# A change to a kernel

A Trainium2 kernel in Tile. Each change is traced through the code before it is run; then its result is given, and at the end why.

## The inputs

From the reference program:

~~~python
D_MODEL = 1024
BATCH = 1
SEQ = 512
DEPTH = 4
N_MIXERS = 3
CHUNK = 64
NORM_EPS = 1e-6
RET_HEADS = 4
RET_QK_DIM = D_MODEL // RET_HEADS
RET_V_DIM = 2 * D_MODEL // RET_HEADS
RET_IN = 2 * RET_HEADS * RET_QK_DIM + 2 * RET_HEADS * RET_V_DIM
ROPE_BASE = 10000.0
CONV_WIDTH = 31
GLA_HEADS = 4
GLA_K_DIM = D_MODEL // 2 // GLA_HEADS
GLA_V_DIM = D_MODEL // GLA_HEADS
GLA_IN = 2 * GLA_HEADS * GLA_K_DIM + 2 * GLA_HEADS * GLA_V_DIM
GLA_GATE_RANK = 16
GLA_GATE_NORMALIZER = 16.0
D_FF = 4 * D_MODEL
N_RET = (DEPTH + 2) // 3
N_CONV = (DEPTH + 1) // 3
N_GLA = DEPTH // 3
F32 = jnp.float32
kernel_name = "hybrid_retention_conformer_gla_encoder"
~~~

The reference program's inputs, by name, type and shape:

~~~text
x: float32 [1, 512, 1024]
positions: int32 [1, 512]
norm_gains: float32 [4, 4, 1024]
ret_w_in: float32 [2, 1024, 6144]
ret_decay_logit: float32 [2, 2, 4]
ret_w_out: float32 [2, 2048, 1024]
conv_w_in: float32 [1, 1024, 2048]
conv_b_in: float32 [1, 2048]
conv_w_dw: float32 [1, 31, 1024]
conv_b_dw: float32 [1, 1024]
conv_ln_gain: float32 [1, 1024]
conv_ln_bias: float32 [1, 1024]
conv_w_out: float32 [1, 1024, 1024]
conv_b_out: float32 [1, 1024]
gla_w_in: float32 [1, 1024, 3072]
gla_gate_w1: float32 [1, 2, 1024, 16]
gla_gate_w2: float32 [1, 2, 16, 512]
gla_gate_b: float32 [1, 2, 512]
gla_norm_gain: float32 [1, 256]
gla_w_out: float32 [1, 1024, 1024]
mlp_w_up: float32 [4, 1024, 4096]
mlp_w_down: float32 [4, 4096, 1024]
~~~

## The kernel

This version passes the check below. Parts that the changes do not touch are left out, as marked.

~~~python
from contextlib import ExitStack
import numpy as np
import concourse.bass as bass
import concourse.tile as tile
from concourse import mybir
from concourse._compat import with_exitstack
F32 = mybir.dt.float32
F32R = mybir.dt.float32r
I32 = mybir.dt.int32
U8 = mybir.dt.uint8
AF = mybir.ActivationFunctionType
ALU = mybir.AluOpType
# ... lines 13 to 16 left out
P = 128
T = 512
D = 1024
KD = D // P
DEPTH = 4
EPS = 1e-6
HEADS = 4
# ... lines 24 to 26 left out
HALVES = ((0, T // 2), (T // 2, T))
# ... lines 28 to 46 left out
def _pieces(n):
    from fractions import Fraction
    rest = Fraction(INV_2PI)
# ... lines 50 to 60 left out
class Panel:
    def __init__(self, hi, lo):
        self.hi, self.lo = hi, lo
        self.w = 8 * P // len(hi)
    def blk(self, i, w=P):
        t, a = divmod(i * w, self.w)
        return self.hi[t][:, a:a + w], self.lo[t][:, a:a + w]
class Stream:
    def __init__(self, K, src, ahead):
        self.K, self.src, self.ahead = K, src, ahead
        self.n = src.shape[0]
        self.ready, self.loaded, self.at = [], 0, 0
        self.aside = {}
    def ring(self):
        K = self.K
        return [[K.wp.tile([P, 8 * P], F32R, name=n, tag=n, bufs=K.wbufs)] for n in ("whi", "wlo")]
    def prep(self, parts=1):
        if self.loaded >= self.n:
            return []
        K = self.K
        nc = K.nc
        i = self.loaded
        self.loaded += 1
        raw = K.wp.tile([P, 8 * P], F32, name="wraw", tag="wraw", bufs=3)
        hi, lo = self.aside.pop(i, self.ring)()
        pan = Panel(hi, lo)
        self.ready.append(pan)
        def load(a, b):
            nc.sync.dma_start(raw[:, a:b], self.src[i][:, a:b])
        def split(a, b):
            for c in range(a, b, min(pan.w, b - a)):
                d = c + min(pan.w, b - a)
                t, o = divmod(c, pan.w)
                h, l = (x[t][:, o:o + d - c] for x in (hi, lo))
                nc.scalar.activation(h, raw[:, c:d], AF.Copy)
                nc.vector.tensor_tensor(l, raw[:, c:d], h.bitcast(F32), ALU.subtract)
        if parts == 1:
            load(0, 8 * P)
            split(0, 8 * P)
        else:
            w = 8 * P // parts
            return [(lambda a=a: load(a, a + w), lambda a=a: split(a, a + w)) for a in range(0, 8 * P, w)]
    def next(self, ahead=None):
        ahead = self.ahead if ahead is None else ahead
        while len(self.ready) < 1 + ahead and self.loaded < self.n:
            self.prep()
        self.at += 1
        return self.ready.pop(0)
    def keep(self, first, allocs):
        for i, fn in enumerate(allocs):
            self.aside[self.at + first + i] = fn
    def fill(self, n):
        while len(self.ready) < n and self.loaded < self.n:
            self.prep()
    def group(self, n, ahead=0):
        self.fill(n + ahead)
        self.at += n
        out, self.ready = self.ready[:n], self.ready[n:]
        return out
def _spare(pool, tag, bufs, w=8 * P):
    def alloc():
        return [[pool.tile([P, w], F32R, name=f"w{tag}", tag=tag, bufs=bufs) for _ in range(8 * P // w)] for _ in range(2)]
    return alloc
class Sums:
# ... lines 125 to 151 stand in the diff
        ps = K.st() if ps is None else ps
        K.nc.tensor.matmul(ps[:, a:b], lhsT=self.ones, rhs=self.acc[:, a:b], start=True, stop=True)
        return ps
class Close:
    def __init__(self, K, layer, which, nxt, late=False):
        self.K, self.layer, self.which, self.nxt, self.late = K, layer, which, nxt, late
        self.ys = [None] * KD
        self.sum = self.r = None
    def y(self, n):
        if self.ys[n] is None:
            self.ys[n] = self.K.hp.tile([P, T], F32, name="y", tag="y", bufs=KD)
        return self.ys[n]
    def first(self, n, ps):
        self.K.nc.scalar.activation(self.y(n), ps, AF.Copy)
    def add(self, n, ps, c=(0, T)):
        a, b = c
        y = self.ys[n][:, a:b]
        self.K.nc.vector.tensor_tensor(y, y, ps[:, a:b], ALU.add)
    def done(self, n, c=(0, T)):
        if self.sum is None:
            self.sum = Sums(self.K, self.K.ones[D])
        self.sum.add(self.ys[n][:, c[0]:c[1]], c)
    def half(self, c):
        K, nc = self.K, self.K.nc
        a, b = c
        if self.r is None:
            self.r = K.rp.tile([P, T], F32, name="ro", tag="ro", bufs=1)
            if self.nxt is not None:
                K.X = K.new_x()
        K.rsqrt(self.r, self.sum.mean(c), c)
        ts = {}
        with K.tc.manual_schedule(engines={DVE}):
            for k in range(KD + 2):
                if k < KD:
                    ts[k] = K.tmp()
                    nc.vector.scalar_tensor_tensor(ts[k][:, a:b], self.ys[k][:, a:b], K.gain(self.layer, self.which, k), self.r[:, a:b], ALU.mult, ALU.mult)
                if 1 <= k <= KD:
                    hk = K.h[k - 1][:, a:b]
                    nc.vector.tensor_tensor(hk, hk, ts[k - 1][:, a:b], ALU.add)
                    if self.nxt is None:
                        nc.sync.dma_start(K.out[(k - 1) * P:k * P, a:b], hk)
                    else:
                        K.split_hi(K.X[k - 1], hk, c, K.gain(*self.nxt, k - 1))
                if k >= 2 and self.nxt is not None:
                    K.split_lo(K.X[k - 2], K.h[k - 2][:, a:b], c, K.gain(*self.nxt, k - 2))
            if b == T and self.late:
                K.norm_sums()
class Kern:
# ... lines 200 to 206 left out
        self.wp = pool("wp")
        self.hp = pool("hp")
        self.tp = pool("tp")
        self.rp = pool("rp")
        self.pp = pool("pp", space=PSUM)
# ... lines 212 to 219 left out
        self.W = Stream(self, wst, 3)
# ... lines 221 to 230 left out
    def after(self, us, fn):
        self.later.append([us, fn])
    def tick(self, us):
        for e in self.later:
            e[0] -= us
        while self.later and self.later[0][0] <= 0:
            self.later.pop(0)[1]()
    def flush(self):
        while self.later:
            self.later.pop(0)[1]()
    def col(self, name, i=0):
        c = _COLS[name] + i
        return self.cst[:, c:c + 1]
    def gain(self, layer, which, i):
        return self.col("gain", (layer * 4 + which) * KD + i)
    def tmp(self):
        return self.tp.tile([P, T], F32, name="tmp", tag="tmp", bufs=4)
    def sq(self, w):
        t, a = self.sqs
        if a + w > T:
            t, a = self.tp.tile([P, T], F32, name="sq", tag="sq", bufs=2), 0
        self.sqs = t, a + w
        return t[:, a:a + w]
    def ps(self):
        return self.pp.tile([P, T], F32, name="ps", tag="ps", bufs=7)
    def st(self):
        return self.pp.tile([P, T], F32, name="st", tag="st", bufs=1)
    def pair(self, pool, tag, bufs, w=T):
        hi = pool.tile([P, w], F32R, name=f"{tag}h", tag=tag, bufs=bufs)
        lo = pool.tile([P, w], F32R, name=f"{tag}l", tag=tag, bufs=bufs)
        return hi, lo
    def split_hi(self, pr, src, c=(0, T), scale=None):
        hi = pr[0][:, c[0]:c[1]]
# ... lines 264 to 267 left out
    def split_lo(self, pr, src, c=(0, T), scale=None):
        hi, lo = pr[0][:, c[0]:c[1]].bitcast(F32), pr[1][:, c[0]:c[1]]
# ... lines 270 to 273 left out
    def split(self, pr, src, c=(0, T), scale=None):
        self.split_hi(pr, src, c, scale)
        self.split_lo(pr, src, c, scale)
    def mm3(self, out, A, B, start, stop):
        mm = self.nc.tensor.matmul
        mm(out, lhsT=A[0], rhs=B[0], start=start, stop=False)
        mm(out, lhsT=A[0], rhs=B[1], start=False, stop=False)
        mm(out, lhsT=A[1], rhs=B[0], start=False, stop=stop)
        self.tick(3 * (out.shape[-1] / 2400 + 0.0025))
# ... lines 283 to 296 left out
    def cut(self, X, c):
        return X[0][:, c[0]:c[1]], X[1][:, c[0]:c[1]]
    def new_x(self):
        return [self.pair(self.hp, "x", 2 * KD) for _ in range(KD)]
    def first_norm(self):
        nc = self.nc
        self.X = self.new_x()
        pieces = []
        with self.tc.manual_schedule(engines={ACT, DVE}):
            nc.scalar.preload_act_table_set("natural_log_exp_and_others")
            for k in range(KD):
                t = self.hp.tile([P, T], F32, name="h", tag="h", bufs=KD)
                self.h.append(t)
                if k % 2 == 0:
                    pieces += self.W.prep(2)
                nc.sync.dma_start(t, self.xT[k * P:(k + 1) * P, :])
                pieces[k][0]()
                self.split(self.X[k], t, scale=self.gain(0, 0, k))
                pieces[k][1]()
        g = DEPTH * 4 * KD
        nc.sync.dma_start(self.cst[:, g:], self.cst_src[:, g:])
    def norm_sums(self):
        self.hsum = Sums(self, self.ones[D])
        for a, b in HALVES:
            for k in range(KD):
                self.hsum.add(self.h[k][:, a:b], (a, b))
    def norm(self, us, then):
        if self.hsum is None:
            self.norm_sums()
        s, self.hsum = self.hsum, None
        self.r, self.waiting = None, []
        def finish():
            self.r = self.rp.tile([P, T], F32, name="rx", tag="rx", bufs=1)
            self.rsqrt(self.r, s.mean((0, T)))
            then()
        self.after(us, finish)
    def when(self, fn):
        if self.waiting is None:
            fn()
        else:
            self.waiting.append(fn)
    def release(self):
        fns, self.waiting = self.waiting, None
        for fn in fns:
            fn()
    def lead(self, n, evac, then=None, us=11.0):
        pan = self.W.group(n)
        pss = [self.ps() for _ in range(n)]
        for c in HALVES:
            for k in range(KD):
                for i in range(n):
                    self.mm3(pss[i][:, c[0]:c[1]], pan[i].blk(k), self.cut(self.X[k], c), k == 0, k == KD - 1)
            self.flush()
        self.W.fill(self.wbufs - n)
        def rest():
            for i in range(n):
                evac(i, pss[i], (0, T))
            self.release()
            if then is not None:
                self.after(2.5, then)
        self.norm(us, rest)
    def proj(self, X=None, ks=KD):
        X = self.X if X is None else X
        p = self.W.next()
        ps = self.ps()
        for k in range(ks):
# ... lines 363 to 369 stand in the diff
                K = len(group[0][1])
                for k in range(K):
                    for ps, (blocks, X, _) in zip(pss, group):
                        self.mm3(ps[:, c[0]:c[1]], blocks[k], self.cut(X[k], c), k == 0, k == K - 1)
# ... lines 374 to 380 stand in the diff
        with self.tc.tile_pool(name="mlp", bufs=1) as mp:
            self.W.keep(FB * 2 * KD - 4, [_spare(mp, "w", 8)] * 4)
            for b in range(FB):
                act = [self.pair(mp, "act", 2 * KD) for _ in range(KD)]
                def up(n, ps, c):
                    lo, hi = c
                    t = self.tmp()
                    nc.vector.scalar_tensor_tensor(t[:, lo:hi], ps[:, lo:hi], 0.0, self.r[:, lo:hi], ALU.max, ALU.mult)
                    nc.scalar.activation(t[:, lo:hi], t[:, lo:hi], AF.Square)
                    self.split(act[n], t[:, lo:hi], c)
                n0 = 0
# ... lines 392 to 394 left out
                for n in range(n0, KD):
                    ps = self.proj()
                    self.when(lambda n=n, ps=ps: up(n, ps, (0, T)))
                def down(n, ps, c):
                    if b == 0:
                        close.first(n, ps)
                    else:
                        close.add(n, ps, c)
                n1 = KD - 4 if b == FB - 1 else KD
                for n in range(n1):
                    down(n, self.proj(act), (0, T))
                    if b == FB - 1:
                        close.done(n)
                if n1 < KD:
                    pan = self.W.group(4, 4)
                    self.trail([([pan[i].blk(k) for k in range(KD)], act, n1 + i) for i in range(4)], down, close)
    def angles(self, pool, tag, bufs, cos, sin):
# ... lines 412 to 417 left out
        nc.vector.tensor_scalar(ang, ang, self.col("inv_freq"), None, ALU.mult)
        ahi = new("ahi", F32R)
        alo = new("alo")
        nc.scalar.activation(ahi, ang, AF.Copy)
        nc.vector.tensor_tensor(alo, ang, ahi.bitcast(F32), ALU.subtract)
        acc, k, f = new("acc"), new("k"), new("f")
        def wrap(dst, src):
            nc.vector.tensor_scalar(k, src, MAGIC, None, ALU.add)
            nc.vector.tensor_scalar(k, k, MAGIC, None, ALU.subtract)
            nc.vector.tensor_tensor(dst, src, k, ALU.subtract)
# ... lines 428 to 430 left out
        for part, nbig, nall in ((ahi.bitcast(F32), 3, 5), (alo, 2, 4)):
            for i in range(nall):
                if i < nbig:
                    po.tensor_scalar(k, part, TURN[i], MAGIC, ALU.mult, ALU.add)
                    po.tensor_scalar(k, k, 1.0, -MAGIC, ALU.mult, ALU.add)
                    po.tensor_scalar(f, part, TURN[i], 0.0, ALU.mult, ALU.add)
# ... lines 437 to 454 left out
    def retention(self, layer, j, close):
        nc = self.nc
        with self.tc.tile_pool(name="ret", bufs=1) as rp:
# ... lines 458 to 470 left out
            rcol = rp.tile([P, HEADS], F32, name="rcol")
# ... lines 472 to 481 left out
            def values(h):
                pan = self.W.group(4)
                v = []
                pss = [self.ps() for _ in range(4)]
                start = layer == 0 and h == 0
                def rest():
                    for t in range(4):
                        v.append(self.pair(rp, "v", 8))
                        self.split(v[t], pss[t], scale=rcol[:, t:t + 1])
# ... lines 491 to 524 left out
            def gates():
                g = []
                for f in range(4):
                    ps = self.proj()
                    g.append(rp.tile([P, T], F32, name="o", tag="o", bufs=4))
                    nc.vector.tensor_tensor(g[f], ps, self.r, ALU.mult)
                    nc.scalar.activation(g[f], g[f], AF.Silu)
                return g
            def gated(o):
                og = []
                for f in range(4):
                    ps = self.proj()
                    t = self.tmp()
                    nc.vector.tensor_tensor(t, ps, self.r, ALU.mult)
                    nc.scalar.activation(t, t, AF.Silu)
                    nc.vector.tensor_tensor(o[f], o[f], t, ALU.mult)
                    og.append(self.pair(rp, "po", 8))
                    self.split(og[f], o[f])
                return og
# ... lines 544 to 552 left out
            def decay(h):
                if h == 0:
                    log_decays()
                E = rp.tile([P, EW], F32, name="E", tag="E", bufs=1)
# ... lines 557 to 560 left out
            def scores(q, k, E):
                ps4 = []
                for s in range(4):
                    ps = self.ps()
                    for i in range(2):
                        self.mm3(ps, self.cut(k[i], (s * P, (s + 1) * P)), q[i], i == 0, i == 1)
                    ps4.append(ps)
                pr = []
                for s in range(4):
                    t = self.tmp()
                    o = 384 - s * P
                    nc.vector.scalar_tensor_tensor(t, ps4[s], 1.0 / 16.0, E[:, o:o + T], ALU.mult, ALU.mult)
                    p = self.pair(rp, "po", 8)
                    self.split(p, t)
                    pr.append(p)
                return pr
            def attend(v, pr, g=None):
                pss = [self.ps() for _ in range(4)]
                for s in range(4):
                    for f in range(4):
                        self.mm3(pss[f], self.cut(v[s], (f * P, (f + 1) * P)), pr[s], s == 0, s == 3)
                s2 = Sums(self, self.ones[512])
                o = []
                for f in range(4):
                    s2.add(pss[f], (0, T))
                    if g is None:
                        o.append(rp.tile([P, T], F32, name="o", tag="o", bufs=4))
                        nc.scalar.activation(o[f], pss[f], AF.Copy)
                    else:
                        o.append(g[f])
                        nc.vector.tensor_tensor(o[f], pss[f], g[f], ALU.mult)
                og = []
                def finish():
                    ro = self.rp.tile([P, T], F32, name="ro", tag="ro", bufs=1)
                    self.rsqrt(ro, s2.mean((0, T)))
                    for f in range(4):
                        nc.vector.tensor_tensor(o[f], o[f], ro, ALU.mult)
                        if g is not None:
                            og.append(self.pair(rp, "po", 8))
                            self.split(og[f], o[f])
                self.after(3.0, finish)
                return o if g is None else og
            def project(h, og):
                for m in range(4):
                    p = self.W.next()
                    for i in range(2):
                        ps = self.ps()
                        for k in range(4):
                            self.mm3(ps, p.blk(4 * i + k), og[k], k == 0, k == 3)
                        if h == 0:
                            close.first(2 * m + i, ps)
                        else:
                            close.add(2 * m + i, ps)
            og = None
            self.W.keep(60, [_spare(rp, t, 8, T) for t in ("qk", "qk", "v", "v")])
            for h in range(HEADS):
                v = values(h)
                q, k = rotated()
                E = decay(h)
# ... lines 620 to 623 left out
                pr = scores(q, k, E)
                og = attend(v, pr, g) if h == 0 else gated(attend(v, pr))
            pan = self.W.group(4, 4)
            tiles = [([pan[n // 2].blk(4 * (n % 2) + k) for k in range(4)], og, n) for n in range(KD)]
            self.trail(tiles, close.add, close, self.side)
    def conv(self, layer, close):
        nc = self.nc
        with self.tc.tile_pool(name="conv", bufs=1) as op:
            self.W.keep(3 * KD - 4, [_spare(op, "w", 8)] * 4)
            with self.tc.tile_pool(name="taps", bufs=1) as cp:
# ... lines 634 to 639 left out
                def inp(n, ps, c):
                    i, gate = n // 2, n % 2 == 0
                    lo, hi = c
# ... lines 643 to 686 left out
                        o = co[i] if n == 0 else cp.tile([P, T], F32, name="pr", tag="pr", bufs=3)
# ... lines 688 to 717 left out
                def pair(i):
                    for n in (2 * i, 2 * i + 1):
                        ps = self.proj()
                        self.when(lambda n=n, ps=ps: inp(n, ps, (0, T)))
# ... lines 722 to 750 left out
            with self.tc.tile_pool(name="outp", bufs=1) as zp:
                Z = [self.pair(zp, "z", 2 * KD) for _ in range(KD)]
                rs = self.rp.tile([P, T], F32, name="ro", tag="ro", bufs=1)
                var = self.tmp()
                mu = msum.mean((0, T), self.ps())
                sq = vsum.mean((0, T))
                seed = self.tmp()
                with self.tc.manual_schedule(engines={ACT, DVE}):
# ... lines 759 to 767 left out
                    def finish(i, c):
# ... lines 769 to 772 left out
                    for c in HALVES:
                        first = c[0] == 0
# ... lines 775 to 778 left out
                        for i in range(KD + 1):
                            if i < KD:
# ... lines 781 to 783 left out
                                elif first:
                                    less_mean(i + 2 - KD, HALVES[1])
                            if i > 0:
                                self.split_lo(Z[i - 1], co[i - 1][:, c[0]:c[1]], c)
                            if first and i == 3:
                                self.rsqrt_newton(rs, var, seed, HALVES[1])
                def outp(n, ps, c):
                    lo, hi = c
                    nc.vector.tensor_scalar(close.y(n)[:, lo:hi], ps[:, lo:hi], self.col("conv_b_out", n), None, ALU.add)
                pan = self.W.group(4)
                pss = [self.ps() for _ in range(4)]
                for c in HALVES:
                    for k in range(KD):
                        for i in range(4):
                            self.mm3(pss[i][:, c[0]:c[1]], pan[i].blk(k), self.cut(Z[k], c), k == 0, k == KD - 1)
                for i in range(4):
                    outp(i, pss[i], (0, T))
                    close.done(i)
                pan = self.W.group(4, 4)
                self.trail([([pan[i].blk(k) for k in range(KD)], Z, 4 + i) for i in range(4)], outp, close)
    def gla(self, layer, close):
        nc = self.nc
        NB = T // P
        G16 = 1.0 / 16.0
        with self.tc.tile_pool(name="gla", bufs=1) as gp:
            reset = gp.tile([P, T], F32, name="reset")
            nc.gpsimd.memset(reset, 1.0)
            nc.gpsimd.memset(reset.rearrange("p (b t) -> p b t", t=P)[:, :, 0:1], 0.0)
            diff = gp.tile([P, P], I32, name="diff", tag="qd", bufs=2)
            nc.gpsimd.iota(diff, pattern=[[-1, P]], base=0, channel_multiplier=1)
            later = gp.tile([P, P], U8, name="later")
            nc.gpsimd.tensor_scalar(later, diff, 0, None, ALU.is_gt)
            rcol = gp.tile([P, NB], F32, name="rcol")
            def tokens():
                st = self.st()
                for t in range(NB):
                    nc.tensor.matmul(st[:, t:t + 1], lhsT=self.r[:, t * P:(t + 1) * P], rhs=self.onecol, start=True, stop=True)
                nc.vector.tensor_copy(rcol, st[:, :NB])
            u1 = self.pair(gp, "og", 8)
            q, k = [None] * HEADS, [None] * HEADS
            def plain(dst, ps, c, scale, tag, bufs):
                lo, hi = c
                if dst[0][dst[1]] is None:
                    dst[0][dst[1]] = gp.tile([P, T], F32, name=tag, tag=tag, bufs=bufs)
                t = dst[0][dst[1]]
                if scale is None:
                    nc.vector.tensor_tensor(t[:, lo:hi], ps[:, lo:hi], self.r[:, lo:hi], ALU.mult)
                else:
                    nc.vector.scalar_tensor_tensor(t[:, lo:hi], ps[:, lo:hi], scale, self.r[:, lo:hi], ALU.mult, ALU.mult)
                return t
            SC = float(P) ** -0.5
            def first(i, ps, c):
                if i == 0:
                    t = self.tmp()
                    nc.vector.tensor_tensor(t[:, c[0]:c[1]], ps[:, c[0]:c[1]], self.r[:, c[0]:c[1]], ALU.mult)
                    self.split(u1, t[:, c[0]:c[1]], c)
                elif i == 1:
                    plain((q, 0), ps, c, SC, "q", 1)
# ... lines 842 to 856 stand in the diff
            def log_gates(h):
                nc.scalar.preload_act_table_set("natural_log_exp_and_others")
                for d in range(2):
                    ln[d] = self.tmp()
                    nc.scalar.activation(ln[d], cum[h, d], AF.Abs)
                    nc.scalar.activation(ln[d], ln[d], AF.Exp, scale=-1.0)
                    nc.scalar.activation(ln[d], ln[d], AF.Ln, bias=1.0)
            tots = {}
            def sums(h):
                for d in range(2):
                    c, l = cum[h, d], ln[d]
                    nc.vector.scalar_tensor_tensor(l, c, 0.0, l, ALU.min, ALU.subtract)
                    nc.vector.tensor_tensor_scan(c, reset, l, 0.0, ALU.mult, ALU.add)
                    tots[h, d] = gp.tile([P, NB], F32, name="tot", tag="tot", bufs=4)
# ... lines 871 to 873 left out
            def decays(h):
                ops[h] = []
                for d in range(2):
                    c, tot = cum[h, d], tots[h, d]
                    qd = gp.tile([P, T], F32, name="qd", tag="qd", bufs=2)
                    kd = gp.tile([P, T], F32, name="kd", tag="kd", bufs=2)
                    ks = gp.tile([P, 3 * P], F32, name="ks", tag="ks", bufs=2)
                    qs = gp.tile([P, 6 * P], F32, name="qs", tag="qs", bufs=2)
                    D = gp.tile([P, NB + 1], F32, name="D", tag="D", bufs=2)
                    nc.vector.tensor_tensor(blocks(qd), blocks(c), c[:, P // 2 - 1::P].unsqueeze(2).to_broadcast([P, NB, P]), ALU.subtract)
                    far = ks if d == 0 else qs[:, :3 * P]
                    nc.vector.tensor_tensor(blocks(far), tot[:, :3].unsqueeze(2).to_broadcast([P, 3, P]), blocks(c[:, :3 * P]), ALU.subtract)
                    ops[h].append((qd, kd, qs, ks, D, tot, far))
            def exps(h):
                nc.scalar.preload_act_table_set("natural_log_exp_and_others")
                for d in range(2):
                    qd, kd, qs, ks, D, tot, far = ops[h][d]
                    sgn = 1.0 if d == 0 else -1.0
                    near = qs[:, :3 * P] if d == 0 else ks
                    nc.scalar.activation(D[:, :NB], tot, AF.Exp, scale=G16)
                    nc.scalar.activation(kd, qd, AF.Exp, scale=-sgn * G16)
                    nc.scalar.activation(qd, qd, AF.Exp, scale=sgn * G16)
                    nc.scalar.activation(far, far, AF.Exp, scale=G16)
                    nc.scalar.activation(near, cum[h, d][:, P:], AF.Exp, scale=G16)
            def operands(h):
                mul = lambda o, a, b: nc.vector.tensor_tensor(o, a, b, ALU.mult)
                for d in range(2):
                    qd, kd, qs, ks, D, _, _ = ops[h][d]
                    mul(qd, q[h], qd)
                    mul(kd, k[h], kd)
                    nc.vector.tensor_tensor(D[:, NB:], D[:, 1:2], D[:, 2:3], ALU.mult)
                    at = lambda t, i: t[:, i * P:(i + 1) * P]
                    def put(o, tgt, i, by=None):
                        if by is None:
# ... lines 908 to 910 left out
                    if d == 0:
                        mul(ks, k[h][:, :3 * P], ks)
                        put(5, 3, 2)
                        put(3, 2, 1)
                        put(4, 3, 2, 2)
                        put(0, 1, 0)
                        put(1, 2, 1, 1)
                        put(2, 3, 2, NB)
                    else:
                        mul(ks, k[h][:, P:], ks)
                        put(5, 0, 0)
                        put(3, 0, 0, 1)
                        put(4, 1, 1)
                        put(0, 0, 0, NB)
# ... lines 925 to 933 stand in the diff
                    mm(blk(pd, s), lhsT=blk(kdb, s), rhs=blk(qdb, s), start=True, stop=True)
                pr = []
                for s in range(NB):
                    ps = self.ps()
                    mm(blk(ps, s), lhsT=blk(kdf, s), rhs=blk(qdf, s), start=True, stop=True)
                    if s < 3:
                        a, n = ((0, 3), (3, 2), (5, 1))[s]
                        mm(ps[:, (s + 1) * P:], lhsT=blk(ksf, s), rhs=qsf[:, a * P:(a + n) * P], start=True, stop=True)
                    if s > 0:
                        a, n = ((5, 1), (3, 2), (0, 3))[s - 1]
                        mm(ps[:, :s * P], lhsT=blk(ksb, s - 1), rhs=qsb[:, a * P:(a + n) * P], start=True, stop=True)
# ... lines 945 to 969 stand in the diff
                        self.mm3(pss[f], self.cut(v[s], (f * P, (f + 1) * P)), pr[s], s == 0, s == NB - 1)
                s2 = Sums(self, self.ones[D])
                o = []
                for f in range(2):
                    s2.add(pss[f], (0, T), scale=2.0)
                    if g is None:
                        o.append(gp.tile([P, T], F32, name="o", tag="o", bufs=2))
                        nc.scalar.activation(o[f], pss[f], AF.Copy)
                    else:
                        o.append(g[f])
                        nc.vector.tensor_tensor(o[f], pss[f], g[f], ALU.mult)
                og = []
                def finish():
                    ro = self.rp.tile([P, T], F32, name="ro", tag="ro", bufs=1)
                    self.rsqrt(ro, s2.mean((0, T)))
                    for f in range(2):
                        nc.vector.scalar_tensor_tensor(o[f], o[f], self.col("gla_norm_gain", f), ro, ALU.mult, ALU.mult)
# ... lines 987 to 993 stand in the diff
                for f in range(2):
                    ps = self.proj()
                    g.append(gp.tile([P, T], F32, name="o", tag="o", bufs=2))
# ... lines 997 to 1009 stand in the diff
                return og
            def project(h, og):
                for m in range(2):
                    p = self.W.next()
                    for i in range(4):
                        ps = self.ps()
                        for kk in range(2):
                            self.mm3(ps, p.blk(2 * i + kk), og[kk], kk == 0, kk == 1)
                        if h == 0:
                            close.first(4 * m + i, ps)
                        else:
                            close.add(4 * m + i, ps)
            def following(h):
# ... lines 1023 to 1061 stand in the diff
                b = [pan[2 * i + n // 4].blk(2 * (n % 4) + kk) for i in range(2) for kk in range(2)]
                tiles.append((b, ogs[-2] + ogs[-1], n))
            self.trail(tiles, close.add, close, self.side)
    def run(self):
# ... lines 1066 to 1071 stand in the diff
            kind, j = layer % 3, layer // 3
            close = Close(self, layer, 1, (layer, 2), True)
            if kind == 0:
                self.retention(layer, j, close)
            elif kind == 1:
                self.conv(layer, close)
            else:
                self.gla(layer, close)
            last = layer + 1 == DEPTH
            self.mlp(Close(self, layer, 3, None if last else (layer + 1, 0), not last and (layer + 1) % 3 == 0))
        self.flush()
@with_exitstack
def kernel_body(ctx: ExitStack, tc: tile.TileContext, xT: bass.AP, pos: bass.AP, cst: bass.AP, wst: bass.AP, out: bass.AP):
    Kern(ctx, tc, xT, pos, cst, wst, out).run()
def _feat(W, n):
    return W[:, n * P:(n + 1) * P].reshape(KD, P, P).transpose(1, 0, 2).reshape(P, 8 * P)
def _retention_panels(w_in, w_out):
    qk, vd = D, 2 * D
    def values(h):
        c = 2 * qk + h * T
        return [w_in[2 * i * P:2 * (i + 1) * P, c:c + T].reshape(2, P, T).transpose(1, 0, 2).reshape(P, 8 * P) for i in range(4)]
    def heads(h):
        return [_feat(w_in[:, o:o + qk], 2 * h + i) for o in (0, qk) for i in range(2)]
    def gates(h, fs):
        return [_feat(w_in[:, 2 * qk + vd:], 4 * h + f) for f in fs]
    def outs(h, ms):
        r = w_out[h * T:(h + 1) * T]
        return [r[:, 2 * m * P:2 * (m + 1) * P].reshape(4, P, 2, P).transpose(1, 2, 0, 3).reshape(P, 8 * P) for m in ms]
    out = []
    for h in range(HEADS):
        out += values(h) + heads(h)
        if h > 0:
            out += outs(h - 1, range(4))
        out += gates(h, range(4))
    return out + outs(HEADS - 1, range(4))
# ... lines 1107 to 1111 left out
def _gla_panels(w_in, w1, w2, w_out):
# ... lines 1113 to 1115 left out
    R = w1.shape[2]
    for d in range(2):
        w1p[:, 32 * d:32 * d + R] = w1[d]
        w2p[32 * d:32 * d + R, d] = w2[d]
    q = lambda h: _feat(w_in, h)
    k = lambda h: _feat(w_in[:, kd:], h)
    g = lambda i: _feat(w_in[:, 2 * kd + vd:], i)
    def values(h):
        c = 2 * kd + 2 * P * h
        return [w_in[4 * i * P:4 * (i + 1) * P, c:c + 2 * P].reshape(4, P, 2 * P).transpose(1, 0, 2).reshape(P, 8 * P) for i in range(2)]
    def outs(h):
        r = w_out[2 * P * h:2 * P * (h + 1)]
# ... lines 1128 to 1138 stand in the diff
    out = []
    for b in range(4):
        out += [_feat(w_up, KD * b + n) for n in range(KD)]
        out += [_feat(w_down[b * D:(b + 1) * D], n) for n in range(KD)]
    return out
def _per_feature(a):
    return a.reshape(-1, P).T
def kernel(**inputs):
    import concourse.bacc as bacc
    from concourse.bass_utils import run_bass_kernel_spmd
    a = {k: np.asarray(v) for k, v in inputs.items()}
    f32 = np.float32
    xT = np.ascontiguousarray(a["x"][0].T)
    pos = np.ascontiguousarray(np.broadcast_to(a["positions"][0], (P, T)))
    half = P
    inv = (np.float64(10000.0) ** (-np.arange(half, dtype=np.float64) / half)).astype(f32)
    parts = [
# ... lines 1156 to 1162 left out
        _per_feature(a["gla_gate_b"][0]),
        _per_feature(a["gla_norm_gain"][0]),
        np.broadcast_to(a["ret_decay_logit"].reshape(1, -1), (P, 2 * 2 * HEADS)),
# ... lines 1166 to 1170 left out
    for layer in range(DEPTH):
# ... lines 1172 to 1174 left out
        elif kind == 1:
# ... lines 1176 to 1182 left out
    for name, arr in (("xT", xT), ("pos", pos), ("cst", cst), ("wst", wst)):
        arrays[f"in_{name}_dram"] = arr
        args.append(nc.dram_tensor(f"in_{name}_dram", arr.shape, mybir.dt.from_np(arr.dtype), kind="ExternalInput").ap())
    args.append(nc.dram_tensor("out_0_dram", (D, T), F32, kind="ExternalOutput").ap())
# ... lines 1187 to 1190 left out
~~~

## The check

Each version is built for the chip and then run in the instruction-level simulator with its race detector on. The run must end, and the outputs must be finite and agree with the reference within bounds. A version can fail by a data race, a semaphore race, a deadlock, NaN or inf, wrong values, a read of memory that it has not written, or a refusal by the build. The simulator fills memory that was never written with NaN and refuses most reads of bytes that still belong to an earlier tile. Tile gives a tile its slot at its first write; tiles of one tag take their slots in the order in which the code first writes them, while other ready work may be reordered; a deadlock over slots is found when the kernel is built.

## Change 1, to the kernel above

~~~diff
--- before.py
+++ after.py
@@ -125,27 +125,22 @@
     def __init__(self, K, ones):
         self.K, self.ones = K, ones
         self.acc = K.rp.tile([P, T], F32, name="acc", tag="acc", bufs=2)
-        self.seen = {}
+        self.seen = []
     def add(self, src, c, square=True, scale=1.0):
         K = self.K
         nc = K.nc
         a, b = c
-        first = [h for h in HALVES if a <= h[0] and h[1] <= b and not self.seen.get(h)]
-        if square:
-            if first:
-                nc.scalar.activation(self.acc[:, a:b], src, AF.Square, scale=scale)
-            else:
-                t = K.sq(b - a)
-                nc.scalar.activation(t, src, AF.Square, scale=scale)
-                nc.vector.tensor_tensor(self.acc[:, a:b], self.acc[:, a:b], t, ALU.add)
+        first = not any(lo <= a and b <= hi for lo, hi in self.seen)
+        self.seen.append(c)
+        acc = self.acc[:, a:b]
+        if first:
+            nc.scalar.activation(acc, src, AF.Square if square else AF.Copy, scale=scale)
+        elif square:
+            t = K.sq(b - a)
+            nc.scalar.activation(t, src, AF.Square, scale=scale)
+            nc.vector.tensor_tensor(acc, acc, t, ALU.add)
         else:
-            if first:
-                nc.scalar.activation(self.acc[:, a:b], src, AF.Copy)
-            else:
-                nc.vector.tensor_tensor(self.acc[:, a:b], self.acc[:, a:b], src, ALU.add)
-        for h in HALVES:
-            if a <= h[0] and h[1] <= b:
-                self.seen[h] = True
+            nc.vector.tensor_tensor(acc, acc, src, ALU.add)
     def mean(self, c, ps=None):
         K = self.K
         a, b = c
@@ -363,7 +358,8 @@
             self.mm3(ps, p.blk(k), X[k], k == 0, k == ks - 1)
         return ps
     def trail(self, tiles, evac, close, side=1):
-        for c in HALVES:
+        pieces = HALVES if close.nxt is not None else self.ends
+        for c in pieces:
             n0 = side if c[0] == 0 else 1
             for group in [tiles[:n0]] + [[t] for t in tiles[n0:]]:
                 pss = [self.ps() for _ in group]
@@ -374,7 +370,7 @@
                 for ps, (_, _, n) in zip(pss, group):
                     evac(n, ps, c)
                     close.done(n, c)
-            self.after(3.0 if c[0] == 0 else 5.0, lambda c=c: close.half(c))
+            self.after(5.0 if c[1] == T else 2.5, lambda c=c: close.half(c))
     def mlp(self, close):
         nc = self.nc
         FB = 4
@@ -842,15 +838,16 @@
                 elif i == 2:
                     plain((k, 0), ps, c, None, "k", 1)
             cum = {}
-            def logits():
-                p = self.W.next()
-                for h in range(HEADS):
-                    for d in range(2):
-                        ps = self.ps()
-                        self.mm3(ps, p.blk(d * HEADS + h), u1, True, True)
-                        c = gp.tile([P, T], F32, name="c", tag="c", bufs=8)
-                        nc.scalar.activation(c, ps, AF.Identity, bias=self.col("gla_gate_b", d * HEADS + h))
-                        cum[h, d] = c
+            def logits(p, h):
+                for d in range(2):
+                    ps = self.ps()
+                    self.mm3(ps, p.blk(d * HEADS + h), u1, True, True)
+                    c = cum[h, d] = gp.tile([P, T], F32, name="c", tag="c01" if h < 2 else "c23", bufs=4)
+                    b = self.col("gla_gate_b", d * HEADS + h)
+                    if h == 0:
+                        nc.scalar.activation(c, ps, AF.Identity, bias=b)
+                    else:
+                        nc.vector.tensor_scalar(c, ps, b, None, ALU.add)
             def blocks(t):
                 return t.rearrange("p (b t) -> p b t", t=P)
             ln, ops = {}, {}
@@ -925,9 +922,9 @@
                         put(1, 1, 1, 2)
                         put(2, 2, 2)
                     ops[h][d] = qd, kd, qs, ks
-            def scores(dec):
+            def scores(h):
                 mm = nc.tensor.matmul
-                (qdf, kdf, qsf, ksf), (qdb, kdb, qsb, ksb) = dec[0], dec[1]
+                (qdf, kdf, qsf, ksf), (qdb, kdb, qsb, ksb) = ops[h]
                 blk = lambda t, i: t[:, i * P:(i + 1) * P]
                 pd = self.ps()
                 for s in range(NB):
@@ -945,25 +942,35 @@
                     t = self.tmp()
                     nc.scalar.activation(t, ps, AF.Copy)
                     nc.vector.copy_predicated(blk(t, s), later, blk(pd, s))
-                    p = self.pair(gp, "p", 4)
+                    p = self.pair(gp, "c01" if h and s > 1 else "p", 4)
                     self.split(p, t)
                     pr.append(p)
                 return pr
-            def values():
-                pan = self.W.group(2)
+            def values(h):
+                pan = self.W.group(2, 2 if h + 1 == HEADS else 3)
                 pss = [self.ps() for _ in range(NB)]
+                v = []
+                def evac(t):
+                    if h != 1:
+                        v.append(self.pair(gp, "v", 8, 2 * P))
+                    elif t % 2 == 0:
+                        w = self.pair(gp, "og", 8)
+                        v.extend([self.cut(w, (0, 2 * P)), self.cut(w, (2 * P, T))])
+                    self.split(v[t], pss[t][:, :2 * P], (0, 2 * P), rcol[:, t:t + 1])
                 for half in ((0, 1), (2, 3)):
                     for kk in range(KD):
                         wb = pan[kk // 4].blk(kk % 4, 2 * P)
                         for t in half:
                             self.mm3(pss[t][:, :2 * P], self.cut(self.X[kk], (t * P, (t + 1) * P)), wb, kk == 0, kk == KD - 1)
-                self.flush()
-                v = []
-                for t in range(NB):
-                    v.append(self.pair(gp, "v", 8, 2 * P))
-                    self.split(v[t], pss[t][:, :2 * P], (0, 2 * P), rcol[:, t:t + 1])
+                    if h > 0:
+                        for t in half:
+                            evac(t)
+                if h == 0:
+                    self.flush()
+                    for t in range(NB):
+                        evac(t)
                 return v
-            def attend(v, pr, g=None):
+            def attend(v, pr, g=None, us=5.0):
                 pss = [self.ps() for _ in range(2)]
                 for s in range(NB):
                     for f in range(2):
@@ -987,7 +994,7 @@
                         if g is not None:
                             og.append(self.pair(gp, "og", 8))
                             self.split(og[f], o[f])
-                self.after(5.0, finish)
+                self.after(us, finish)
                 return o if g is None else og
             def gates():
                 g = []
@@ -997,13 +1004,16 @@
                     nc.vector.tensor_tensor(g[f], ps, self.r, ALU.mult)
                     nc.scalar.activation(g[f], g[f], AF.Silu)
                 return g
-            def gated(o):
+            def gate():
+                ps = self.proj()
+                t = self.tmp()
+                nc.vector.tensor_tensor(t, ps, self.r, ALU.mult)
+                nc.scalar.activation(t, t, AF.Silu)
+                return t
+            def gated(o, g0=None):
                 og = []
                 for f in range(2):
-                    ps = self.proj()
-                    t = self.tmp()
-                    nc.vector.tensor_tensor(t, ps, self.r, ALU.mult)
-                    nc.scalar.activation(t, t, AF.Silu)
+                    t = gate() if f or g0 is None else g0
                     nc.vector.tensor_tensor(o[f], o[f], t, ALU.mult)
                     og.append(self.pair(gp, "og", 8))
                     self.split(og[f], o[f])
@@ -1023,39 +1033,45 @@
                 plain((q, h + 1), self.proj(), (0, T), SC, "q", 1)
                 plain((k, h + 1), self.proj(), (0, T), None, "k", 1)
             ogs = []
-            self.W.keep(30, [_spare(gp, "c", 8, T), _spare(gp, "c", 8, T)])
+            self.W.keep(30, [_spare(gp, "c01", 4, T), _spare(gp, "c23", 4, T)])
             with self.tc.manual_schedule(engines={ACT}):
                 self.lead(3, first, tokens, 7.0)
-                v = values()
-                logits()
+                v = values(0)
+                p = self.W.next()
+                logits(p, 0)
                 log_gates(0)
+                for h in range(1, HEADS):
+                    logits(p, h)
                 sums(0)
                 decays(0)
                 exps(0)
                 operands(0)
                 g = gates()
+                following(0)
                 for h in range(HEADS):
-                    more = h + 1 < HEADS
-                    if more:
+                    last = h + 1 == HEADS
+                    if not last:
                         log_gates(h + 1)
                         sums(h + 1)
-                    if h > 0:
-                        v = values()
-                    if 0 < h < HEADS - 1:
-                        project(h - 1, ogs[h - 1])
-                    if h == 0:
-                        following(h)
-                    pr = scores(ops[h])
-                    if more:
+                    if h > 1:
+                        v = values(h)
+                    pr = scores(h)
+                    if not last:
                         decays(h + 1)
                         exps(h + 1)
-                    o = attend(v, pr, g if h == 0 else None)
                     if h == 0:
-                        self.after(5.2, lambda h=h: operands(h + 1))
-                    elif more:
+                        v1 = values(1)
+                    elif not last:
                         following(h)
+                    if not last:
                         operands(h + 1)
-                    ogs.append(o if h == 0 else gated(o))
+                    g0 = gate() if last else None
+                    o = attend(v, pr, g if h == 0 else None, 3.0 if last else 6.0)
+                    if h == 0:
+                        v = v1
+                    elif not last:
+                        project(h - 1, ogs[h - 1])
+                    ogs.append(o if h == 0 else gated(o, g0))
             pan = self.W.group(4, 4)
             tiles = []
             for n in range(KD):
@@ -1066,6 +1082,7 @@
         self.taps = [(0, 10)] * 2 + [(10, 10)] * 2 + [(12, 10)] * 2 + [(16, 5), (31, 0)]
         self.shift_at = 60.0
         self.side = 6
+        self.ends = HALVES
         self.norm_at, self.tok_at = 22.0, 4.5
         self.first_norm()
         for layer in range(DEPTH):
@@ -1128,11 +1145,12 @@
         return [r[:, 4 * m * P:4 * (m + 1) * P].reshape(2, P, 4, P).transpose(1, 2, 0, 3).reshape(P, 8 * P) for m in range(2)]
     out = [_feat(w1p, 0), q(0), k(0)] + values(0) + [w2p.reshape(P, 8 * P)]
     gates = lambda h: [g(2 * h), g(2 * h + 1)]
-    out += gates(0) + [q(1), k(1)]
+    out += gates(0) + [q(1), k(1)] + values(1)
     for h in range(1, HEADS):
-        out += values(h)
+        if h > 1:
+            out += values(h)
         if h < HEADS - 1:
-            out += outs(h - 1) + [q(h + 1), k(h + 1)]
+            out += [q(h + 1), k(h + 1)] + outs(h - 1)
         out += gates(h)
     return out + outs(HEADS - 2) + outs(HEADS - 1)
 def _mlp_panels(w_up, w_down):
~~~

### Trace

1. Hunks in order.
 - `Sums`: `seen` becomes a list of spans; the first write of `acc` is picked by containment.
 - `trail`: `pieces` from `self.ends`; the delays become 2.5 and 5.0.
 - `logits(p, h)`: per head; tag "c" (8) becomes "c01" and "c23" (4 each); heads 1 to 3 use VectorE.
 - `scores(h)`: pairs s = 2, 3 go to "c01" when h > 0.
 - `values(h)`: fills 2 or 3 panels ahead; head 1's values live in "og"; for h > 0 evacuation follows each half.
 - `attend`: delay `us`. `gate`/`gated(o, g0)`: head 3's first gate is made before `attend`.
 - Main loop reordered: `values(1)` now stands between `scores(0)` and `attend(0)`.
 - `self.ends = HALVES`; panel order altered.

2. `Sums`. In `mlp` the first `done(n)` gives (0,512), then the trail gives (0,256) and (256,512), both inside a seen span, so they accumulate. In retention and `gla` `close.done` gives only halves: n = 0 of each half is first and writes its own columns. The Copy path now carries `scale`, default 1.0. No column is read before a first write in the printed calls.

3. `trail`. `self.ends` is set in `run` before any layer, and both choices are HALVES. The delays only move where `close.half` is emitted. `later` is popped from the front, so the first half precedes the second. Closed.

4. Panel order. The code takes w1p, q0, k0; values 0; w2p; gates 0; q1, k1; values 1; then for h = 1 q2, k2, outs 0, gates 1; for h = 2 values 2, q3, k3, outs 1, gates 2; for h = 3 values 3, gates 3; then outs 2 and 3. The builder emits 12 + 6 + 8 + 4 + 4 = 34 in that order. `keep(30, ...)` names the panels at 30 and 31, the first two of the last group.

5. "c01". Four `cum` tiles of heads 0 and 1 come first. `scores(1)` takes four tiles (s = 2, 3, hi and lo); the last readers of `cum[1]`, in `exps(1)`, are emitted at h = 0. `scores(2)` follows `attend(1)`. At h = 3, `values(3)` leaves panels 28 and 29, so `gate()` fills to four and prepares 30 into "c01" while `pr[2]` and `pr[3]` still hold it. Its split waits on `attend(3)`, whose operands were split earlier on ScalarE; PSUM holds at most the gate and two tiles more. No cycle there.

6. "og". u1 (2) + v1 (4) + og0 (4) exceed 8, but u1's last reader, `logits`, is already emitted. og1 follows `attend(1)`, which frees v1. og2 needs og0 read by `project(0)` at h = 1, og3 needs og1 read at h = 2. Closed.

7. `gated(o, g0)` at h = 3. Is `o[0]` normalised before it is multiplied? `attend` ends with `self.after(us, finish)`, us = 3.0, and returns. `finish` holds the `scalar_tensor_tensor` with gain and `ro`. It runs only from `tick` (inside `mm3`) or `flush`. For f = 0, `t = ... else g0`, so no matmul is traced: `nc.vector.tensor_tensor(o[f], o[f], t, ALU.mult)` and `self.split(og[f], o[f])` come at once. `finish` fires during the second gate's projection, after `og[0]` was split. Head 3's first block thus enters the output projection without RMS scale or gain. Before, `proj()` stood first: 24 × 0.2158 = 5.18 µs, above 5.0. Heads 1 and 2 have `project(h - 1, ...)`, 16 × 0.6475 = 10.4 µs, above 6.0. So wrong values follow if the kernel builds.

8. PSUM slots at h = 0. `self.pair(gp, "c01" if h and s > 1 else "p", 4)` gives tag "p" for all four pairs when h = 0: eight tiles in four slots. `pr[0]` and `pr[1]` fill them, and `pr[2]` waits for `attend(0)` at s = 0 to read `pr[0]` for both f = 0 and f = 1.
 The region is `manual_schedule(engines={ACT})`, so ScalarE keeps code order: copy s0, hi p0, copy s1, hi p1, copy s2, hi p2. The body of `split_hi` is left out. The printed `Stream.split` makes hi on `nc.scalar`, and `Close.half` staggers `split_lo` one trip behind `split_hi` under a DVE order, as for two engines. With hi on ScalarE, the queue stands at hi p2.

9. What holds PSUM then? Tag "ps" has 7 slots. `pd` is live, because `copy_predicated` for s = 3 needs the copy of s3. The ps of s3 is live, because its copy stands behind hi p2. Next in code is `v1 = values(1)`, whose `pss` takes four tiles; their evacuation, `self.split(v[t], ...)`, has its hi part behind hi p2 too. That is 1 + 1 + 4 = 6.
 `attend(0)` needs two: a0 takes the seventh slot and a1 finds none. Tiles of a tag are first written in code order, so a0 and a1 cannot pass the four of `values(1)`.

10. Does any slot free itself? s0, s1 and s2 are already counted free. `pd`, s3 and the value tiles wait for ScalarE; a0 waits for later s and so for `pr[2]`; `pr[0]` waits for the f = 1 matmul on a1. The cycle is hi p2 → a1 → evacuation → hi p2. Before the change `attend(0)` came straight after `exps`, with pd + s3 + a0 + a1 = 4 tiles. The later heads escape it through "c01".

11. Remaining order. `following(0)` writes q[1] in the single "q" slot after `operands(0)` read q[0]. `decays(1)` reuses the "qd" slots after `scores(0)`. `operands(1)` follows `following(0)`. `tokens` fills `rcol` by the `flush` in `values(0)`. These close.

12. Weighing. Two faults stand. The slot cycle at head 0 holds on every schedule if the hi split is on ScalarE, and is met while the kernel is built. The unnormalised block of head 3 is certain in the printed code but needs a finished build. The forecast is a deadlock over the PSUM slots at `attend(0)`, with wrong values as the alternative should `split_hi` use another engine.

Verdict before the run: it deadlocks (chance of passing: 3 in 100).

### Result

The version deadlocked.

~~~text
DeadlockException: Deadlock detected!
Tile wraw_12165 (needed by I-12168, InstDMACopy from kernel.py::89) is waiting for a slot of tag 'wraw' (without tag= or offset=, a tile's tag is its name) of pool 'wp' (bufs=3); all of that tag's slots are held by wraw_11865, wraw_11871, wraw_12132.
Tile ph_11826 (needed by I-11828, InstActivation from kernel.py::260) is waiting for a slot of tag 'p' of pool 'gla' (bufs=4); all of that tag's slots are held by ph_11804, ph_11815, pl_11805, pl_11816.
Tile ps_12010 (needed by I-12014, InstMatmult from kernel.py::274) is waiting for a slot of tag 'ps' (without tag= or offset=, a tile's tag is its name) of pool 'pp' (bufs=7); all of that tag's slots are held by ps_11793, ps_11830, ps_11877, ps_11878, ps_11879, ps_11880, ps_12009.
If the tiles on a line above must be live at the same time, raise bufs= for their tag or give some of them another tag.
  line 1205, in kernel: with tile.TileContext(nc, schedule_with_timeline_sim=True) as tc, tc.manual_schedule(engines={mybir.EngineType.PE}):
~~~

## Trying a fix

Steps 8 to 10 found it: `ph_11826` is hi p2, `ps_12010` is a1, behind `pd` (`ps_11793`), s3 (`ps_11830`), the value tiles `ps_11877` to `ps_11880` and a0 (`ps_12009`). `wraw_12165` likely starves behind the stalled ScalarE. Step 7's unnormalised `o[0]` is mended too.

~~~diff
--- before.py
+++ after.py
@@ -943,5 +943,5 @@
                     nc.scalar.activation(t, ps, AF.Copy)
                     nc.vector.copy_predicated(blk(t, s), later, blk(pd, s))
-                    p = self.pair(gp, "c01" if h and s > 1 else "p", 4)
+                    p = self.pair(gp, "og", 8) if h == 0 and s == 3 else self.pair(gp, "c01" if s > 1 else "p", 4)
                     self.split(p, t)
                     pr.append(p)
@@ -1013,6 +1013,7 @@
             def gated(o, g0=None):
                 og = []
+                ts = [gate() if f or g0 is None else g0 for f in range(2)]
                 for f in range(2):
-                    t = gate() if f or g0 is None else g0
+                    t = ts[f]
                     nc.vector.tensor_tensor(o[f], o[f], t, ALU.mult)
                     og.append(self.pair(gp, "og", 8))
~~~

Head 0's third pair takes the two "c01" slots that `exps(0)` frees; the fourth makes "og" 2 + 2 + 4 = 8, so no split waits for `attend(0)`. The later `og[0]` tiles reuse the slots of `u1` and that pair. At head 3 the second gate's 5.18 µs passes 3.0, so `finish` precedes the multiply; two gates fit four "tmp" slots. No space is added. Left-out lines and later hidden faults remain the risk. Chance of passing: 77 in 100.

The patched version passed the check.

The run confirms that the version with both hunks builds and passes; it was not run on a chip. Neither hunk was tested alone, so the run does not prove that the `gated` hunk for step 7 was needed. The patch cures the slot cycle and keeps `values(1)` before `attend(0)`. It gives up spare "og" slots, and heads 1 and 2 too now trace both gates before the first multiply.

## Why change 1 failed

The deciding rule is stated with the check: tiles of one tag are first written in code order, and a deadlock over slots is found when the kernel is built. With ScalarE held to code order as well, a split that waits for `attend(0)` also stops the evacuations that would free its PSUM tiles.

Before the change tag "p" had the same 4 slots, but no `values` stood between `scores(0)` and `attend(0)`: 1 + 1 + 2 = 4 of 7 PSUM tiles.

On a chip. The build stops while the instructions are being ordered, so no program exists and nothing reaches a chip.

The trace in hindsight. Steps 8 to 10 decided it: their count, 1 + 1 + 4 + 1 = 7, agrees with the holders printed.

Step 8 rested on the left-out body of `split_hi`; the message names an activation for the waiting hi tile, which settles that this hi runs on ScalarE. The values' splits pass a scale, and that path is not printed, but their four tiles still being held fits hi on ScalarE there too.

Step 7's second fault was not shown by a run, since the build stopped first, but it holds in the printed code. In the patched version the second gate's projection is traced before the first multiply; its 5.18 µs passes 3.0, so `finish` is emitted in time.

To carry over. When a block that takes several tiles of a tag is moved between a producer and its consumer, add up the live tiles of that tag while an in-order engine is stalled on a slot that only the consumer frees. Check especially a branch, such as `h and s > 1`, that leaves the first trip on the small tag. When a matmul is moved ahead of the call that defers a callback, check that enough ticks are still left before the callback's result is used.
